# A change to a kernel

A Trainium2 kernel in raw Bass. Each change is traced through the code before it is run; then its result is given, and at the end why.

## The inputs

From the reference program:

~~~python
D_MODEL = 1024
BATCH = 1
SEQ = 512
DEPTH = 1
HEAD_DIM = 64
N_DIFF_HEADS = 4
DIFF_V_DIM = 2 * HEAD_DIM
N_SB_HEADS = 8
DIFF_QK_WIDTH = N_DIFF_HEADS * 2 * HEAD_DIM
DIFF_V_WIDTH = N_DIFF_HEADS * DIFF_V_DIM
SB_WIDTH = N_SB_HEADS * HEAD_DIM
MIX_WIDTH = DIFF_V_WIDTH + SB_WIDTH
QKV_WIDTH = 2 * DIFF_QK_WIDTH + DIFF_V_WIDTH + 3 * SB_WIDTH
QKV_SPLITS = (DIFF_QK_WIDTH, 2 * DIFF_QK_WIDTH, 2 * DIFF_QK_WIDTH + DIFF_V_WIDTH,
              2 * DIFF_QK_WIDTH + DIFF_V_WIDTH + SB_WIDTH,
              2 * DIFF_QK_WIDTH + DIFF_V_WIDTH + 2 * SB_WIDTH)
D_FF = 2816
CONV_WIDTH = 3
N_BUCKETS = 32
MAX_DISTANCE = 128
Q_BLOCK = 128
RMS_EPS = 1e-6
MIX_WIDTH_2 = D_MODEL
NSA_HEADS = MIX_WIDTH_2 // 2 // HEAD_DIM
NSA_KV_HEADS = 2
SWA_HEADS = MIX_WIDTH_2 // 2 // HEAD_DIM
SWA_KV_HEADS = 2
CMP_BLOCK = 32
CMP_STRIDE = 16
CMP_HIDDEN = 256
SEL_BLOCK = 64
SEL_TOPK = 16
SEL_Q_CHUNK = 64
NSA_WINDOW = 512
SWA_WINDOW = 128
BAND_BLOCK = 128
N_NSA_BRANCHES = 3
def setup_inputs(seed=0):
    out = dict(first_inputs(seed))
    for name, value in second_inputs(seed + 1).items():
        if name != "x":
            out[name + "_2"] = value
    return out
def setup_inputs(seed=0):
    import zlib
    import numpy as np
    out = dict(_drawn_inputs(seed))
    spreads = {}
    factors = {'lambda_q1': 3.721,
     'lambda_k1': 2.7,
     'lambda_q2': 64.0,
     'conv_b': 6.533,
     'cmp_k_pos_2': 27.021,
     'cmp_k_b1_2': 64.0,
     'cmp_v_b1_2': 21.551,
     'swa_sinks_2': 6.992}
    for name, (base, spread) in spreads.items():
        noise = np.random.default_rng([zlib.crc32(name.encode()), seed]).standard_normal(out[name].shape)
        drawn = base * np.exp(spread * noise) if base else spread * noise
        out[name] = jnp.asarray(drawn.astype(out[name].dtype))
    for name, factor in factors.items():
        out[name] = (out[name] * factor).astype(out[name].dtype)
    return out
~~~

## The kernel

This version passes the check below. Parts that the changes do not touch are left out, as marked.

~~~python
from contextlib import ExitStack
import math
import numpy as np
import concourse.bass as bass
from concourse import mybir
F32 = mybir.dt.float32
F32R = mybir.dt.float32r
I32 = mybir.dt.int32
ALU = mybir.AluOpType
ACT = mybir.ActivationFunctionType
AX_X = mybir.AxisListType.X
P = 128
T = 512
TB = T // P
D = 1024
KC = D // P
HD = 64
# ... lines 18 to 20 left out
RING = 6
AHEAD = RING - 1
DEEP = 4
EPS = 1e-6
LAM_INIT = 0.8 - 0.6 * math.exp(-0.3 * 0)
SCALE = HD ** -0.5
# ... lines 27 to 29 left out
N_DIFF, N_SB, N_NSA, N_SWA = 4, 8, 8, 8
CMP_BLOCK, CMP_STRIDE, CMP_HID = 32, 16, 256
NCMP = (T - CMP_BLOCK) // CMP_STRIDE + 1
# ... lines 33 to 83 left out
def fill2_unit(name):
    return U_FILL2 + FILL2_TASKS.index(name)
# ... lines 86 to 107 left out
    runs = [(b, b, b) for b in range(exact)]
# ... lines 109 to 113 left out
        at = d[large == b]
# ... lines 115 to 117 left out
def build(nc, weights, x_t, params, rows, table_t, bias_line, out_t):
    with ExitStack() as top:
        def sem(name):
            return top.enter_context(nc.semaphore(name))
        def sb(name, shape, dtype=F32, ctx=top):
            return ctx.enter_context(nc.sbuf_tensor(name, shape, dtype))
        row = sb("row", [P, N_ROW])
        epsc = sb("epsc", [P, 1])
        rcol = sb("rcol", [P, TB])
        sb("gap0", [P, 8])
        w_hi = sb("w_hi", [P, RING, UNIT], F32R)
        with ExitStack() as scope:
            stage = sb("stage", [P, RING, UNIT], ctx=scope)
# ... lines 131 to 138 left out
        gates = sb("gates", [P, TB, 3 * N_NSA])
# ... lines 140 to 143 left out
        with ExitStack() as scope:
            Y2 = sb("Y2", [P, KC, T], ctx=scope)
        H_hi = sb("H_hi", [P, KC, T], F32R)
        H_lo = sb("H_lo", [P, KC, T], F32R)
        with ExitStack() as scope:
            A = sb("A", [P, FC, T], ctx=scope)
            A_hi = sb("A_hi", [P, DEEP, T], F32R, scope)
            A_lo = sb("A_lo", [P, DEEP, T], F32R, scope)
            conv = sb("conv", [P, 2, 2, T], ctx=scope)
        with ExitStack() as scope:
            with ExitStack() as inner:
                kp_hi_flat = sb("kp_hi", [P, 2 * T], F32R, inner)
                kp_lo_flat = sb("kp_lo", [P, 2 * T], F32R, inner)
            L1 = sb("L1", [P, 2, T], ctx=scope)
            scratch = sb("scratch", [P, 2 * T], ctx=scope)
            with ExitStack() as inner:
                C_hi = sb("C_hi", [P, 8, T], F32R, inner)
                with ExitStack() as part:
                    C = sb("C", [P, 8, T], ctx=part)
                C_lo = sb("C_lo", [P, 8, T], F32R, inner)
            with ExitStack() as inner:
                K_hi = sb("K_hi", [P, 2, T], F32R, inner)
                with ExitStack() as part:
                    K_f = sb("K_f", [P, 2, T], ctx=part)
                K_lo = sb("K_lo", [P, 2, T], F32R, inner)
                QF = sb("QF", [P, 6, T], ctx=inner)
                B_hi = sb("B_hi", [P, T], F32R, inner)
                with ExitStack() as part:
                    B_f = sb("B_f", [P, T], ctx=part)
                B_lo = sb("B_lo", [P, T], F32R, inner)
                Q_hi = sb("Q_hi", [P, 2, T], F32R, inner)
                Q_lo = sb("Q_lo", [P, 2, T], F32R, inner)
            with ExitStack() as inner:
                T_hi = sb("T_hi", [P, KC, T], F32R, inner)
            QK = sb("QK", [P, 16, T], ctx=scope)
            V = sb("V", [P, 2, TB, T], ctx=scope)
            O = sb("O", [P, TB, D], ctx=scope)
            with ExitStack() as inner:
                T_lo = sb("T_lo", [P, KC, T], F32R, inner)
            strip = sb("strip", [P, 8, T], ctx=scope)
            L0 = sb("L0", [P, 2, T], ctx=scope)
            ident_r = sb("ident_r", [P, P], F32R, scope)
            mask_r = sb("mask_r", [P, P], F32R, scope)
            cdist = sb("cdist", [P, P], ctx=scope)
            vc = sb("vc", [P, 2, HD], ctx=scope)
            kcT = sb("kcT", [P, 32], ctx=scope)
            hid = sb("hid", [P, 2, 2, 2 * NCMP], ctx=scope)
        W, WT = sq, tmp
        line = O[0:N_DIFF, 0, 0:LINE]
        kpair = V[:, 1, 0:2, :]
        def as_windows(t):
            return t[:, 0:16 * 2 * NCMP].rearrange("p (j n) -> p j n", j=16)
        kp_hi, kp_lo = as_windows(kp_hi_flat), as_windows(kp_lo_flat)
        kp = as_windows(scratch)
        def LM(m, n):
            return (L0, L1)[m][:, n % 2, :]
        def hidden(s):
            return QF[0:2 * NCMP, 0, s * CMP_HID:(s + 1) * CMP_HID]
        HOME2 = {"ks": K_f[:, 0, :], "kw": K_f[:, 1, :], "kb": B_f[:, :], "kc": QF[:, 0, :], "vc": QF[:, 1, :]}
        for r in range(4):
            HOME2[f"q{r}"], HOME2[f"qb{r}"] = QF[:, 2 + r, :], QF[:, 1 + r, :]
        def cmp_L(g):
            return L1[:, g, :]
        def cmp_PT(h):
            return scratch[:, bass.ts(h, P)]
        def swa_strip(h):
            home = V[:, 1, h // 2, :]
            return home[:, (h % 2) * 256:(h % 2 + 1) * 256]
        PS = top.enter_context(nc.psum_tensor("PS", [P, 8, T], F32))
        def pc(name, k, n=1):
            a, _ = PARAMS[name]
            return par[:, a + k:a + k + n]
        loaded = [sem(f"loaded{i}") for i in range(RING)]
        hi_done = sem("hi_done")
        lo_done = sem("lo_done")
        unit_done = sem("unit_done")
        x_loaded = [sem(f"x_loaded{i}") for i in range(4)]
        x0_loaded, w0_loaded, w0_hi, w0_lo, gain_loaded = map(sem, ("x0_loaded", "w0_loaded", "w0_hi", "w0_lo", "gain_loaded"))
# ... lines 222 to 239 left out
        def wait_unit(eng, u):
            done, count = unit_end[u]
            eng.wait_ge(done, count)
# ... lines 243 to 279 left out
        STAT = 6
# ... lines 281 to 284 left out
        def dve_add(dve, n, k):
# ... lines 286 to 288 left out
            dve.tensor_tensor(n.total, sq[:, 0, :] if k == 1 else n.total, sq[:, k % 2, :],
                              ALU.add).then_inc(n.added, 1)
        def pe_stat(pe, n):
            pe.wait_ge(n.added, n.adds)
            mm = pe.matmul(PS[:, STAT, :], ones[:, :], n.total, start=True, stop=n.fold)
            if not n.fold:
                pe.wait_ge(n.squared, KC)
                mm = pe.matmul(PS[:, STAT, :], ones[:, :], sq[:, (KC - 1) % 2, :], start=False, stop=True)
            mm.then_inc(norm_summed, 1)
# ... lines 298 to 305 left out
        def act_fold(act, n, k):
            n.wait_ready(act, k)
            act.activation(H_hi[:, k, :], X[:, k, :], ACT.Copy, scale=pc(n.name, k)).then_inc(n.hi, 1)
# ... lines 309 to 317 left out
        def dve_norm(dve, n, wait=True):
# ... lines 319 to 337 left out
        def dve_post(dve, n):
            dve.wait_ge(norm_inverse, n.at)
            for k in range(KC):
                if k >= 2:
                    dve.wait_ge(n.x_done, k - 1)
                dve.scalar_tensor_tensor(out=tmp[:, k % 2, :], in0=n.place(k), scalar=pc(n.name, k),
                                         in1=rstd[:, :], op0=ALU.mult, op1=ALU.mult).then_inc(n.scaled, 1)
                dve.wait_ge(n.scaled, k + 1)
                dve.tensor_tensor(X[:, k, :], X[:, k, :], tmp[:, k % 2, :], ALU.add).then_inc(n.x_done, 1)
# ... lines 347 to 351 left out
        def pe_chunk(pe, slot, bank, hi=H_hi, lo=H_lo):
# ... lines 353 to 370 left out
        def act_hi(act, u):
            if u < N_UNITS:
                slot = u % RING
                act.wait_ge(loaded[slot], 16 * (u // RING + 1))
                act.activation(w_hi[:, slot, :], stage[:, slot, :], ACT.Copy).then_inc(hi_done, 1)
        def act_next(act, u):
            act_hi(act, u + AHEAD)
        zs = sem("zs")
# ... lines 379 to 387 left out
        def pe_ffn(pe, inst, u_up, u_dn, norm):
# ... lines 389 to 391 left out
            for u in range(4, 2 * FC):
                pe.wait_ge(lo_done, u_up + u + 1)
                if u >= 6 and u % 2 == 0:
                    pe.wait_ge(zs, z0 + u - 4)
                pe_chunk(pe, (u_up + u) % RING, pair_bank(u // 2) + u % 2)
            for f in range(FC - 2):
# ... lines 398 to 400 left out
                for at, m in enumerate(FIRST_ORDER if f == 0 else range(KC)):
                    if f == 0 and at in (2, 4, 6):
                        pe.wait_ge(zs, z0 + 2 * FC - 6 + at)
                    mm = split_matmul(pe, PS[:, m, :], slot, bass.ts(m, P), A_hi[:, f % DEEP, :], A_lo[:, f % DEEP, :],
                                      f == 0, False)
                mm.then_inc(unit_done, 1)
            pe.wait_ge(lo_done, u_dn + FC)
            for m in LAST_ORDER[inst]:
                for f in (FC - 2, FC - 1):
                    if m == LAST_ORDER[inst][0]:
                        pe.wait_ge(a_lo_done, inst * FC + f + 1)
                    mm = split_matmul(pe, PS[:, m, :], (u_dn + f) % RING, bass.ts(m, P), A_hi[:, f % DEEP, :],
                                      A_lo[:, f % DEEP, :], False, f == FC - 1)
                mm.then_inc(y_done[inst], 1)
        def act_ffn(act, inst, u_up, u_dn, convolved):
            g0 = inst * FC
            def split(f):
# ... lines 418 to 420 left out
                act.activation(A_hi[:, f % DEEP, :], A[:, f, :], ACT.Copy).then_inc(a_hi_done, 1)
            def gate(n):
# ... lines 423 to 426 left out
                else:
                    act.wait_ge(zs, 2 * (g0 + n) + 1)
                    act.activation(conv[:, i, 0, :], conv[:, i, 0, :], ACT.Silu).then_inc(gated, 1)
            for n in range(FC):
# ... lines 431 to 434 left out
                if convolved:
                    act.wait_ge(zs, 2 * (g0 + n) + 2)
# ... lines 437 to 451 left out
        def dve_ffn(dve, inst, u_up, u_dn, convolved):
            g0 = inst * FC
            def gate(n):
                dve.wait_ge(zs, 2 * (g0 + n) + 2)
# ... lines 456 to 458 left out
                dve.tensor_tensor(A[:, n, :], conv[:, n % 2, 0, :], conv[:, n % 2, 1, :], ALU.mult).then_inc(prod, 1)
# ... lines 460 to 463 left out
            for n in range(FC):
# ... lines 465 to 472 left out
                for j in range(2):
                    dve.tensor_tensor(z[j], PS[:, pair_bank(n) + j, :], rstd[:, :], ALU.mult).then_inc(zs, 1)
# ... lines 475 to 479 left out
                if convolved:
                    def tap(back, j):
                        c = pc("conv_w", (2 * (2 - back) + j) * FC + n)
                        y = conv[:, i, j, back:T]
                        dve.scalar_tensor_tensor(out=y, in0=z[j][:, 0:T - back], scalar=c, in1=y,
                                                 op0=ALU.mult, op1=ALU.add).then_inc(conv_step, 1)
# ... lines 486 to 508 left out
        def half_maps(q, k, m, i, k0, nk):
            rows = slice(m * HD, (m + 1) * HD)
            return [(a[rows, bass.ts(i, P)], b[rows, k0:k0 + nk]) for a in q for b in k]
# ... lines 512 to 514 left out
        for p, (kind, c) in enumerate(GROUPS1):
            q, k = chunk1(2 * p), chunk1(2 * p + 1)
            groups1.append(len(items1))
            for i in range(TB):
                k0, nk, s0 = full(i)
                if kind == "diff":
                    item(items1, kind="diff", i=i, keys=(k0, nk), group=p,
                         maps=[half_maps(q, k, m, i, k0, nk) for m in range(2)],
                         bias=strip[:, c, s0:s0 + nk],
                         v=[V[:, 0, kb, bass.ts(c, P)] for kb in range(nk // P)],
                         out=O[:, i, bass.ts(c, P)])
                else:
                    for m in range(2):
                        h = 2 * c + m
                        item(items1, kind="sb", i=i, keys=(k0, nk), group=p,
                             maps=[half_maps(q, k, m, i, k0, nk)],
                             v=[V[:, 1, kb, bass.ts(h, HD)] for kb in range(nk // P)],
                             out=O[:, i, T + h * HD:T + (h + 1) * HD])
        for p in range(8):
            c, q = p % 4, queries2(p)
            groups2.append(len(items2))
            for i in range(TB):
                if p < 4:
                    k0, nk, s0 = full(i)
                    for branch in range(2):
                        k = keys2(("ks", "kw")[branch])
                        for g in range(2):
                            h = 4 * g + c
                            item(items2, kind="soft", i=i, keys=(k0, nk), group=p,
                                 maps=[half_maps(q, k, g, i, k0, nk)],
                                 bias=strip[:, h, s0:s0 + nk],
                                 v=[V[:, 0, kb, branch * P + g * HD:branch * P + (g + 1) * HD] for kb in range(nk // P)],
                                 out=O[:, i, bass.ts(h, HD)], add=(branch == 1),
                                 gate=gates[:, i, 3 * h + 1 + branch:3 * h + 2 + branch], sink=None)
                else:
                    k0, nk = max(i - 1, 0) * P, min(i + 1, 2) * P
                    k = keys2("kb")
                    for g in range(2):
                        h = 4 * g + c
                        item(items2, kind="soft", i=i, keys=(k0, nk), group=p,
                             maps=[half_maps(q, k, g, i, k0, nk)],
                             bias=swa_strip(h)[:, 256 - nk:256],
                             v=[V[:, 0, k0 // P + kb, 2 * P + g * HD:2 * P + (g + 1) * HD] for kb in range(nk // P)],
                             out=O[:, i, T + h * HD:T + (h + 1) * HD], add=False, gate=None,
# ... lines 559 to 570 left out
        class Attn:
            def __init__(self, name, items, groups, scale):
                self.name, self.items, self.groups, self.scale = name, items, groups, scale
                self.preps = []
                self.prep_hi = sem(f"{name}_prep_hi")
                self.prep_lo = sem(f"{name}_prep_lo")
                self.hooks = {"pe0": {}, "pe": {}, "act0": {}, "act": {}, "dve0": {}, "dve": {}}
                self.qk_done = sem(f"{name}_qk_done")
                self.s_read = sem(f"{name}_s_read")
                self.pre_done = sem(f"{name}_pre_done")
                self.exp_done = sem(f"{name}_exp_done")
                self.comb = sem(f"{name}_comb")
                self.turned = sem(f"{name}_turned")
                self.wt_ready = sem(f"{name}_wt_ready")
                self.pv_done = sem(f"{name}_pv_done")
                self.o_done = sem(f"{name}_o_done")
        at1 = Attn("at1", items1, groups1, 1.0)
        at2 = Attn("at2", items2, groups2, SCALE)
# ... lines 589 to 595 stand in the diff
                self.hi, self.lo = parts
                self.n = len(a.preps)
                a.preps.append(self)
            def act_split(self, act):
                if self.free_after:
                    act.wait_ge(self.a.qk_done, self.free_after)
                act.wait_ge(qk_evac[0 if self.a is at1 else 1], self.evac)
                act.activation(self.hi, self.src, ACT.Copy).then_inc(self.a.prep_hi, 1)
            def dve_split(self, dve):
                dve.wait_ge(self.a.prep_hi, self.n + 1)
                dve.tensor_tensor(self.lo, self.src, self.hi.bitcast(F32), ALU.subtract).then_inc(self.a.prep_lo, 1)
        def hook(a, engine, step, what):
            a.hooks[engine].setdefault(step, []).append(what)
        for ci in range(16):
            Prep(at1, C[:, ci % 8, :], chunk1(ci), ci + 1, ci // 2)
        def dve_chunk(dve, ci):
# ... lines 612 to 615 left out
            dve.scalar_tensor_tensor(out=q.src, in0=PS[:, CHUNK_BANK[ci], :], scalar=1.0 if ci % 2 else SCALE,
                                     in1=rstd[:, :], op0=ALU.mult, op1=ALU.mult).then_inc(qk_evac[0], 1)
        for ci in range(4, 16):
            at = filled(FILL1, 24 * (ci - 3)) + 1
            hook(at1, "dve0", at, lambda dve, ci=ci: dve_chunk(dve, ci))
            hook(at1, "act", at, at1.preps[ci].act_split)
            hook(at1, "act", at, lambda act, ci=ci: act_next(act, chunk_unit(ci)))
            hook(at1, "dve0", at + 2, at1.preps[ci].dve_split)
        def prep2(name, parts, group, free_after=0):
            return Prep(at2, HOME2[name], parts, EVAC2.index(name) + 1, group, free_after)
        ks_, kw_ = prep2("ks", keys2("ks"), 0), prep2("kw", keys2("kw"), 0)
        q0 = prep2("q0", queries2(0), 0)
        for p in range(1, 8):
# ... lines 629 to 632 left out
            hook(at2, "act", step, q.act_split)
            hook(at2, "dve0", step + 2, q.dve_split)
            if p == 3:
                kb_ = prep2("kb", keys2("kb"), 4)
                step = filled(FILL2, fill2_steps("kb")) + 1
                hook(at2, "act", step, kb_.act_split)
                hook(at2, "dve0", step + 2, kb_.dve_split)
        def dve_evac2(dve, name):
            if name == "qb0":
                dve.wait_ge(cm["raw"], 128)
            elif name == "qb1":
                dve.wait_ge(cm["s"], 2)
            u = fill2_unit(name) if name in FILL2_TASKS else U_MIX + MIX_FIRST.index(name)
            wait_unit(dve, u)
            dve.tensor_tensor(HOME2[name], PS[:, BANK2.get(name, 6), :], rstd[:, :], ALU.mult).then_inc(qk_evac[1], 1)
        for e, name in enumerate(FILL2_TASKS):
            at = filled(FILL2, fill2_steps(name)) + 1
            hook(at2, "act", at, lambda act, u=U_FILL2 + e: act_next(act, u))
            if name in MIX_AT:
                hook(at2, "dve0", at, lambda dve, name=name: dve_evac2(dve, name))
        hook(at1, "pe0", 2, lambda pe: pe.wait_ge(v_ready[0], 2 * TB))
        hook(at1, "dve0", groups1[1], lambda dve: dve.wait_ge(strips_done[0], 17))
        hook(at2, "pe0", 2, lambda pe: pe.wait_ge(v_ready[1], TB))
        v_ready = [sem("v_ready1"), sem("v_ready2")]
        strips_done = [sem("strips_done1"), sem("strips_done2")]
        def pe_attn(pe, a, fill=None, per_item=()):
# ... lines 659 to 662 left out
            for n in range(len(items) + 3):
# ... lines 664 to 670 left out
                if it is not None and (it.kind == "diff" or n % 2 == 0):
                    pair = [it] if it.kind == "diff" else [it, items[n + 1]]
                    maps = [(x, m) for x in pair for m in range(len(x.maps))]
                    if it.map0 >= 2:
                        pe.wait_ge(a.s_read, it.map0 - 1)
                    for y in range(4):
                        for x, m in maps:
                            q, k = x.maps[m][y]
                            mm = pe.matmul(PS[:, x.bank[m], 0:x.nk], q, k, start=(y == 0),
                                           stop=(y == 3 and x.kind != "sb"))
                            if y == 3 and (x.kind == "soft" or m == 1):
                                mm.then_inc(a.qk_done, 1)
# ... lines 683 to 687 left out
                if 2 <= n < len(items) + 2:
# ... lines 689 to 692 left out
                    for kb in range(it.nk // P):
                        mm = pe.transpose(PS[:, T_PS + it.n % 2, bass.ts(kb, P)], W[:, it.n % 2, bass.ts(kb, P)], ident[:, :])
                    mm.then_inc(a.turned, 1)
                run_fill(late)
                if n >= 3:
# ... lines 698 to 701 left out
                    for kb in range(it.nk // P):
                        mm = pe.matmul(PS[:, PV_PS, 0:it.dv], WT[:, it.n % 2, bass.ts(kb, P)], it.v[kb],
                                       start=(kb == 0), stop=(kb == it.nk // P - 1))
                    mm.then_inc(a.pv_done, 1)
                for what in a.hooks["pe"].get(n, []):
                    what(pe)
        def act_attn(act, a, link, after):
            items = a.items
            for n in range(len(items) + 2):
# ... lines 711 to 743 left out
                if n >= 2:
# ... lines 745 to 748 left out
                    act.activation(WT[:, it.n % 2, 0:it.nk], PS[:, T_PS + it.n % 2, 0:it.nk], ACT.Copy).then_inc(a.wt_ready, 1)
                for what in a.hooks["act"].get(n, []):
                    what(act)
        def dve_attn(dve, a, link, after):
            items = a.items
            for n in range(len(items) + 4):
                if n >= 4:
                    it = items[n - 4]
                    dve.wait_ge(a.pv_done, it.n + 1)
                    pv = PS[:, PV_PS, 0:it.dv]
                    if it.kind == "soft" and it.add:
                        dve.wait_ge(a.o_done, it.n)
                        dve.scalar_tensor_tensor(out=it.out, in0=pv, scalar=it.st[:, 6:7], in1=it.out,
                                                 op0=ALU.mult, op1=ALU.add).then_inc(a.o_done, 1)
                    elif it.kind != "sb":
                        dve.tensor_scalar(it.out, pv, it.st[:, 6:7], None, ALU.mult).then_inc(a.o_done, 1)
                    else:
                        dve.tensor_copy(it.out, pv).then_inc(a.o_done, 1)
# ... lines 767 to 791 left out
                if 1 <= n < len(items) + 1:
# ... lines 793 to 796 left out
                    elif it.kind == "diff":
# ... lines 798 to 805 left out
                        dve.scalar_tensor_tensor(out=W[:, it.n % 2, 0:it.nk], in0=z1, scalar=it.st[:, 7:8], in1=z0,
                                                 op0=ALU.mult, op1=ALU.add).then_inc(a.comb, 1)
# ... lines 808 to 822 left out
        def pe_turn1(pe, b, g):
# ... lines 824 to 826 left out
            elif g < 4:
                pe.wait_ge(cm["used"], TB)
            else:
                pe.wait_ge(at2.o_done, groups2[6] if g < 6 else len(items2))
# ... lines 831 to 834 left out
            for i in range(TB):
                mm = pe.transpose(PS[:, bank, bass.ts(i, P)], O[:, i, bass.ts(k, P)], ident[:, :])
                if i == TB - 1:
                    mm.then_inc(o_turned[b], 1)
# ... lines 839 to 842 left out
        def act_turn1(act, b, g):
            act.wait_ge(o_turned[b], g + 1)
            act.activation(turned(b, g)[0], PS[:, 6 + g % 2, :], ACT.Copy).then_inc(o_hi[b], 1)
# ... lines 846 to 850 left out
        def pe_wo1(pe, b, j, groups):
            u = (U_WO, U_WO2)[b] + j
            for g in groups:
# ... lines 854 to 856 left out
                for x, (w, h) in enumerate(((w_hi, hi), (w_hi, lo), (w_lo, hi))):
                    mm = pe.matmul(PS[:, j, :], w[:, u % RING, cols], h, start=(g == 0 and x == 0),
                                   stop=(g == 7 and x == 2))
                    if g == 7 and x == 2:
                        mm.then_inc(unit_done, 1)
                    yield
        def pe_chunk_steps(pe, u, bank):
            pe.wait_ge(lo_done, u + 1)
            for k in range(KC):
                for x, (w, h) in enumerate(((w_hi, H_hi), (w_hi, H_lo), (w_lo, H_hi))):
                    mm = pe.matmul(PS[:, bank, :], w[:, u % RING, bass.ts(k, P)], h[:, k, :],
                                   start=(k == 0 and x == 0), stop=(k == KC - 1 and x == 2))
                    if k == KC - 1 and x == 2:
                        mm.then_inc(unit_done, 1)
# ... lines 871 to 885 left out
        def pe_mlp(pe, name):
            s, t = name[4] == "v", int(name[5])
            u = fill2_unit(name)
            if t == 0:
                pe.wait_ge(cm["kp_lo"], s + 1)
                if s == 1:
                    pe.wait_ge(cm["mlp"], 1)
                else:
                    pe.wait_ge(qk_evac[1], EVAC2.index("vc") + 1)
            pe.wait_ge(lo_done, u + 1)
            o = PS[0:2 * NCMP, 7, 0:CMP_HID]
            for j4 in range(4):
# ... lines 898 to 902 left out
                mm = pe.matmul(o, kp_lo[:, j, :], w_hi[:, u % RING, cols], start=False, stop=(j == 15))
                if j4 == 3:
                    mm.then_inc(unit_done, 1)
                yield
        def pe_fill2(pe):
            for name in FILL2_TASKS:
# ... lines 909 to 913 left out
                elif name == "vc":
                    pe.wait_ge(v_ready[1], TB)
# ... lines 916 to 945 left out
        def pool_heads(pool, run):
            done_to = HEAD_RUNS[0][0]
            for p in range(8):
# ... lines 949 to 952 left out
                pool.tensor_tensor(z, cols, cols, ALU.mult).then_inc(head_sq, 1)
# ... lines 954 to 956 left out
                if heads == 1:
# ... lines 958 to 961 left out
                    pool.tensor_tensor(x, x, r, ALU.mult).then_inc(head_mul, 1)
                    pool.wait_ge(head_mul, 2 * p + 1)
                    pool.tensor_tensor(x, x, g, ALU.mult).then_inc(head_mul, 1)
                    pool.wait_ge(head_mul, 2 * p + 2)
                else:
# ... lines 967 to 969 left out
                    pool.tensor_tensor(x, x, r, ALU.mult).then_inc(head_mul, 1)
                    pool.wait_ge(head_mul, 2 * p + 1)
                    pool.tensor_tensor(x, x, g, ALU.mult).then_inc(head_mul, 1)
                    pool.wait_ge(head_mul, 2 * p + 2)
                pool.sem_inc(o_ready, 1)
        def dve_head(p):
            def what(dve):
                _, heads, _ = head_group(p)
                dve.wait_ge(head_sq, p + 1)
                dve.tensor_reduce(small[:, 16:16 + heads * TB], scratch[:, 0:T].rearrange(
                    "p (n d) -> p n d", n=heads * TB), AX_X, ALU.add).then_inc(head_sum, 1)
            return what
        def act_head(p):
            def what(act):
                _, heads, _ = head_group(p)
                act.wait_ge(head_sum, p + 1)
                a, r = small[:, 16:16 + heads * TB], small[:, 24:24 + heads * TB]
                act.activation(r, a, ACT.Ln, bias=epsc[:, 0:1], scale=heads / P).then_inc(head_ln, 1)
                act.wait_ge(head_ln, p + 1)
                act.activation(r, r, ACT.Exp, scale=-0.5).then_inc(head_root, 1)
            return what
        for p in range(7):
            at = groups1[p + 1] + 6
            hook(at1, "dve", at, dve_head(p))
            hook(at1, "act", min(at + 1, len(items1) + 1), act_head(p))
        for g in range(6):
            at = filled(FILL1, 24 * 12 + 4 * (g + 1)) + 1
            hook(at1, "act0", at, lambda act, g=g: act_turn1(act, 0, g))
            hook(at1, "dve0", at + 1, lambda dve, g=g: dve_turn1(dve, 0, g))
        rcol_turned = sem("rcol_turned")
        rcol_done = sem("rcol_done")
        def pe_rcol(pe, n):
            pe.wait_ge(norm_inverse, n.at)
            for tb in range(TB):
                mm = pe.transpose(PS[:, STAT, bass.ts(tb, P)], rstd[:, bass.ts(tb, P)], ident[:, :])
            mm.then_inc(rcol_turned, 1)
        def dve_rcol(dve, b):
            dve.wait_ge(rcol_turned, b + 1)
            dve.tensor_copy(rcol[:, :], PS[:, STAT, :].rearrange("p (b c) -> p b c", b=TB)[:, :, 0]).then_inc(rcol_done, 1)
# ... lines 1009 to 1011 left out
        def dve_windows(s):
            def what(dve):
                dve.wait_ge(cm["raw"], 64 * (s + 1))
                if s == 1:
                    wait_unit(dve, fill2_unit("cmp_k3"))
                win = bass.AP(tensor=kpair.tensor, offset=kpair.offset,
                              ap=[kpair.ap[0], [2, 16], [T, 2], [CMP_STRIDE, NCMP]])
                pos = pc("pos_k" if s == 0 else "pos_v", 0, 16).unsqueeze(2).unsqueeze(3).to_broadcast([P, 16, 2, NCMP])
                dve.tensor_tensor(kp.rearrange("p j (g c) -> p j g c", g=2), win, pos, ALU.add).then_inc(cm["kp"], 1)
            return what
        def act_windows(s):
            def what(act):
                act.wait_ge(cm["kp"], s + 1)
                act.activation(kp_hi, kp, ACT.Copy).then_inc(cm["kp_hi"], 1)
            return what
        def dve_windows_lo(s):
            def what(dve):
                dve.wait_ge(cm["kp_hi"], s + 1)
                dve.tensor_tensor(kp_lo, kp, kp_hi.bitcast(F32), ALU.subtract).then_inc(cm["kp_lo"], 1)
            return what
        def act_hidden(s):
            def what(act):
                act.wait_ge(cm["raw"], 64)
                wait_unit(act, fill2_unit(("cmp_k3", "cmp_v3")[s]))
                act.activation(hidden(s), PS[0:2 * NCMP, 7, 0:CMP_HID], ACT.Copy).then_inc(cm["mlp"], 1)
            return what
        def pe_hidden(pe):
            pe.wait_ge(cm["mlp"], 2)
            for s in range(2):
                for half in range(2):
                    at = s * CMP_HID + half * P
                    mm = pe.transpose(PS[:, 7, at:at + 2 * NCMP], hidden(s)[:, bass.ts(half, P)],
                                      ident[0:2 * NCMP, 0:2 * NCMP])
            mm.then_inc(cm["pre_t"], 1)
        def act_gelu(act):
            act.wait_ge(cm["pre_t"], 1)
            for s in range(2):
                for half in range(2):
                    at = s * CMP_HID + half * P
                    act.activation(hid[:, s, half, :], PS[:, 7, at:at + 2 * NCMP], ACT.Gelu_apprx_tanh,
                                   bias=pc("b1_k" if s == 0 else "b1_v", half)).then_inc(cm["hid"], 1)
            act.preload_act_table_set("natural_log_exp_and_others")
        def pe_second(pe):
            pe.wait_ge(cm["hid"], 4)
            for g in range(2):
                for half in range(2):
                    pe.matmul(PS[g * HD:(g + 1) * HD, 7, P:P + NCMP], pc("w2_k", half * HD, HD),
                              hid[:, 0, half, g * NCMP:(g + 1) * NCMP], start=(half == 0), stop=(half == 1))
            for i in range(4):
                for g in range(2):
                    for half in range(2):
                        mm = pe.matmul(PS[32 * i:32 * i + NCMP, 7, g * HD:(g + 1) * HD],
                                       hid[:, 1, half, g * NCMP:(g + 1) * NCMP], pc("w2_v", half * HD, HD),
                                       start=(half == 0), stop=(half == 1))
            mm.then_inc(cm["kv"], 1)
        def act_second(act):
            act.wait_ge(cm["kv"], 1)
            act.activation(kcT[:, 0:NCMP], PS[:, 7, P:P + NCMP], ACT.Copy).then_inc(cm["kv_sb"], 1)
# ... lines 1070 to 1108 stand in the diff
        def act_cmp_exp(g):
            def what(act):
                act.wait_ge(cm["l"], g + 1)
                act.activation(cmp_L(g), cmp_L(g), ACT.Exp, scale=SCALE).then_inc(cm["e"], 1)
            return what
        def dve_cmp_probs(g):
            def what(dve):
                mx = small[:, 32:48]
                dve.wait_ge(cm["e"], g + 1)
                dve.tensor_reduce(mx, cmp_logits(g), AX_X, ALU.add).then_inc(cm["zz"], 1)
                dve.wait_ge(cm["zz"], 4 * g + 1)
                dve.tensor_scalar(mx, mx, 0.5, None, ALU.max).then_inc(cm["zz"], 1)
                dve.wait_ge(cm["zz"], 4 * g + 2)
                dve.reciprocal(mx, mx).then_inc(cm["zz"], 1)
                dve.wait_ge(cm["zz"], 4 * g + 3)
                gv = gates[:, :, 12 * g:12 * g + 12].rearrange("p i (r b) -> p r i b", b=3)[:, :, :, 0]
                m4 = mx.rearrange("p (r i) -> p r i", i=4)
                dve.tensor_tensor(m4, m4, gv, ALU.mult).then_inc(cm["zz"], 1)
                dve.wait_ge(cm["zz"], 4 * g + 4)
                dve.tensor_tensor(cmp_logits(g), cmp_logits(g), mx.unsqueeze(2).to_broadcast([P, 16, NCMP]),
                                  ALU.mult).then_inc(cm["p"], 1)
            return what
        def pe_cmp_turn(g):
            def what(pe):
                pe.wait_ge(cm["p"], g + 1)
                pe.wait_ge(cm["l"], 2)
                if g == 1:
                    pe.wait_ge(cm["pt"], 1)
                for r in range(4):
                    mm = pe.transpose(PS[:, 7, bass.ts(r, P)], cmp_L(g)[:, bass.ts(r, P)], ident[:, :])
                mm.then_inc(cm["t"], 1)
            return what
        def act_cmp_turn(g):
            def what(act):
# ... lines 1143 to 1164 stand in the diff
            for h in range(4):
                dve.tensor_scalar(swa_strip(h), swa_strip(h + 4), 16.0, None, ALU.mult).then_inc(swa_done, 1)
        hook(at2, "dve0", groups2[4], lambda dve: dve.wait_ge(swa_done, 4))
        hook(at2, "dve", filled(FILL2, fill2_steps("q3")) + 4, dve_swa_late)
        for s, at in ((0, filled(FILL2, fill2_steps("kc")) + 5), (1, filled(FILL2, fill2_steps("cmp_k3")) + 2)):
            hook(at2, "dve", at, dve_windows(s))
            hook(at2, "act", at + 1, act_windows(s))
            hook(at2, "dve", at + 2, dve_windows_lo(s))
        for s in range(2):
            hook(at2, "act0", filled(FILL2, fill2_steps(("cmp_k3", "cmp_v3")[s])) + 1, act_hidden(s))
        at = filled(FILL2, fill2_steps("cmp_v3")) + 2
        hook(at2, "pe", at, pe_hidden)
# ... lines 1177 to 1194 stand in the diff
            hook(at2, "dve0", at + 1, lambda dve, g=g: dve_turn1(dve, 1, g))
        @block.sync
        def _(sp):
            def load(u0, u1):
                for u in range(u0, u1):
                    if u >= RING:
                        wait_unit(sp, u - RING)
                    sp.dma_start(stage[:, u % RING, :], weights[ORDER[u]]).then_inc(loaded[u % RING], 16)
            first = weights[ORDER[0]]
            sp.dma_start(stage[:, 0, 0:T], first[:, 0:T]).then_inc(w0_loaded, 16)
            sp.dma_start(stage[:, 0, T:UNIT], first[:, T:UNIT]).then_inc(loaded[0], 16)
            load(1, 2)
            for pair in range(1, 4):
                sp.dma_start(X[:, 2 * pair:2 * pair + 2, :], x_t[:, 2 * pair:2 * pair + 2, :]).then_inc(x_loaded[pair], 16)
                if pair < 3:
                    load(pair + 1, pair + 2)
            sp.dma_start(par[:, KC:], params[:, KC:]).then_inc(par_loaded, 16)
            sp.dma_start(tab[:, :], table_t).then_inc(tab_loaded, 16)
            sp.dma_start(row[:, :], rows.to_broadcast([P, N_ROW])).then_inc(row_loaded, 16)
            load(4, fill2_unit("kc") + RING)
            sp.wait_ge(qk_evac[1], EVAC2.index("kc") + 1)
            for s in range(2):
                if s == 1:
                    load(fill2_unit("kc") + RING, fill2_unit("vc") + RING + 1)
                    sp.wait_ge(cm["kp"], 1)
                    sp.wait_ge(qk_evac[1], EVAC2.index("vc") + 1)
                for g in range(2):
                    src = QF[g * HD:(g + 1) * HD, s, :]
                    sp.dma_start(kpair[0:HD, g, :], src).then_inc(cm["raw"], 16)
                    sp.dma_start(kpair[HD:P, g, 0:T - 1], src[:, 1:T]).then_inc(cm["raw"], 16)
            load(fill2_unit("vc") + RING + 1, N_UNITS)
# ... lines 1226 to 1230 left out
        def _(pool):
# ... lines 1232 to 1265 left out
            dist, cd = L1[:, 0, :], L1[:, 1, 0:P]
# ... lines 1267 to 1270 left out
            pool.tensor_copy(dist, di).then_inc(const_done, 1)
            pool.tensor_copy(cd, ci).then_inc(const_done, 1)
            pool.wait_ge(const_done, 12)
            pool.affine_select(out=WT[:, 1, 0:256], in_=dist[:, 256:512], compare_op=ALU.is_ge, fill=FAR,
# ... lines 1275 to 1278 left out
            pool.affine_select(out=dist, in_=dist, compare_op=ALU.is_ge, fill=FAR,
# ... lines 1280 to 1286 left out
        def _(act):
# ... lines 1288 to 1298 left out
            act.activation(w_hi[:, 0, 0:T], stage[:, 0, 0:T], ACT.Copy).then_inc(w0_hi, 1)
# ... lines 1300 to 1302 left out
            act.activation(w_hi[:, 0, T:UNIT], stage[:, 0, T:UNIT], ACT.Copy).then_inc(hi_done, 1)
# ... lines 1304 to 1346 left out
            for j in range(KC):
                wait_unit(act, U_WO + j)
                act_square(act, n_attn_post, j, PS[:, j, :])
                if j < KC - 1:
                    act.activation(QK[:, j, :], PS[:, j, :], ACT.Copy).then_inc(n_attn_post.ready, 1)
# ... lines 1352 to 1361 left out
            for k, m in enumerate(LAST_ORDER[0]):
                act.wait_ge(y_done[0], k + 1)
                act_square(act, n_ffn_post, k, PS[:, m, :])
                if m in MOVED:
                    act.activation(Y2[:, m, :], PS[:, m, :], ACT.Copy).then_inc(y_moved, 1)
# ... lines 1367 to 1394 left out
            act.wait_ge(v_ready[1], TB)
# ... lines 1396 to 1412 left out
        def _(pe):
# ... lines 1414 to 1441 left out
            pe.wait_ge(v_ready[0], TB)
# ... lines 1443 to 1474 left out
        def _(dve):
# ... lines 1476 to 1488 left out
            for m in range(2):
                a = row[:, ROW_LAM + 2 * m * HD:ROW_LAM + (2 * m + 1) * HD]
                b = row[:, ROW_LAM + (2 * m + 1) * HD:ROW_LAM + (2 * m + 2) * HD]
                dve.tensor_tensor_reduce(out=tmp[:, 0, m * HD:(m + 1) * HD], in0=a, in1=b, scale=1.0, scalar=0.0, op0=ALU.mult,
                                         op1=ALU.add, accum_out=small[:, 2 + m:3 + m]).then_inc(lam_e, 1)
# ... lines 1494 to 1501 left out
            dve.tensor_scalar(gain, gain, 1.0 - LAM_INIT, None, ALU.mult).then_inc(gain_ready, 1)
# ... lines 1503 to 1513 left out
            for tb in range(TB):
                dve.tensor_scalar(V[:, 0, tb, :], PS[:, 2 + tb, :], rcol[:, tb:tb + 1], None, ALU.mult).then_inc(v_ready[0], 1)
# ... lines 1516 to 1538 left out
            def residual(inst, norm, k):
                dve.wait_ge(y_done[inst], k + 1)
                dve.scalar_tensor_tensor(out=X[:, k, :], in0=PS[:, k, :], scalar=0.5, in1=X[:, k, :],
                                         op0=ALU.mult, op1=ALU.add).then_inc(norm.ready, 1)
# ... lines 1543 to 1569 left out
            for j in range(KC + 1):
                if j < KC:
                    wait_unit(dve, U_WO2 + j)
                    dve.tensor_tensor(X[:, j, :], X[:, j, :], PS[:, j, :], ALU.add).then_inc(n_ffn2.ready, 1)
# ... lines 1574 to 1582 left out
            for k in range(KC):
                dve.scalar_tensor_tensor(out=Y2[:, k, :], in0=X[:, k, :], scalar=pc("final", k),
                                         in1=rstd[:, :], op0=ALU.mult, op1=ALU.mult).then_inc(n_final.scaled, 1)
def kernel(**inp):
# ... lines 1587 to 1630 left out
    rows = np.concatenate([np.asarray(inp[n]).reshape(-1) for n in (
# ... lines 1632 to 1645 left out
~~~

## The check

Each version is built for the chip and then run in the instruction-level simulator with its race detector on. The run must end, and the outputs must be finite and agree with the reference within bounds. A version can fail by a data race, a semaphore race, a deadlock, NaN or inf, wrong values, a read of memory that it has not written, or a refusal by the build. The simulator fills memory that was never written with NaN and refuses most reads of bytes that still belong to an earlier tile.

## Change 1, to the kernel above

~~~diff
--- before.py
+++ after.py
@@ -589,7 +589,7 @@
         qk_evac = [sem("qk_evac1"), sem("qk_evac2")]
         T_PS, PV_PS = 3, 5
         cm = {k: sem("cm_" + k) for k in (
-            "raw", "kp", "kp_hi", "kp_lo", "mlp", "pre_t", "hid", "kv", "kv_sb", "z", "zz", "s", "l", "e", "p", "t", "pt", "pv", "used")}
+            "raw", "kp", "kp_hi", "kp_lo", "mlp", "pre_t", "hid", "kv", "kv_sb", "blank", "z", "zz", "s", "l", "e", "p", "t", "pt", "pv", "used")}
         class Prep:
             def __init__(self, a, src, parts, evac, group, free_after=0):
                 self.a, self.src, self.evac, self.group, self.free_after = a, src, evac, group, free_after
@@ -1070,39 +1070,49 @@
             for i in range(4):
                 act.activation(vc[32 * i:32 * i + NCMP, :, :], PS[32 * i:32 * i + NCMP, 7, 0:2 * HD].rearrange(
                     "p (g d) -> p g d", g=2), ACT.Copy).then_inc(cm["kv_sb"], 1)
-        def pe_cmp_s(g, r):
+        def pe_cmp_s(half):
             def what(pe):
-                if r == 0:
-                    pe.wait_ge(cm["kv_sb"], 5)
-                    if g == 1:
-                        pe.wait_ge(cm["l"], 1)
-                for i in range(TB):
-                    mm = pe.matmul(PS[:, 7, r * P + i * 32:r * P + i * 32 + NCMP],
-                                   QF[g * HD:(g + 1) * HD, 2 + r, bass.ts(i, P)], kcT[g * HD:(g + 1) * HD, 0:NCMP],
-                                   start=True, stop=True)
-                if r == 3:
-                    mm.then_inc(cm["s"], 1)
+                pe.wait_ge(cm["kv_sb"], 5)
+                if half == 1:
+                    pe.wait_ge(cm["z"], 4)
+                for r in (2 * half, 2 * half + 1):
+                    for i in range(TB):
+                        for g in range(2):
+                            at, rows = g * 2 * P + (r % 2) * P + i * 32, slice(g * HD, (g + 1) * HD)
+                            mm = pe.matmul(PS[:, 7, at:at + NCMP], QF[rows, 2 + r, bass.ts(i, P)], kcT[rows, 0:NCMP],
+                                           start=True, stop=True)
+                mm.then_inc(cm["s"], 1)
             return what
         def cmp_logits(g):
             return cmp_L(g).rearrange("p (h c) -> p h c", c=32)[:, :, 0:NCMP]
-        def dve_cmp_logits(g):
+        def dve_cmp_blank(g):
             def what(dve):
-                dve.wait_ge(cm["s"], g + 1)
+                wait_unit(dve, fill2_unit("cmp_v3"))
+                dve.memset(cmp_L(g), 0.0).then_inc(cm["blank"], 1)
+            return what
+        def dve_cmp_logits(half):
+            def what(dve):
+                dve.wait_ge(cm["s"], half + 1)
+                dve.wait_ge(cm["blank"], 2)
                 dist = cdist[:, :].rearrange("p (i c) -> p i c", i=4)
-                z = cmp_L(g).rearrange("p (h i c) -> p h i c", h=4, i=4)
-                zs = PS[:, 7, :].rearrange("p (h i c) -> p h i c", h=4, i=4)
+                zs = PS[:, 7, :].rearrange("p (g r i c) -> p g r i c", g=2, r=2, i=4)
+                for g in range(2):
+                    z = cmp_L(g).rearrange("p (h i c) -> p h i c", h=4, i=4)
+                    for r in (2 * half, 2 * half + 1):
+                        f = -2.0 ** (-8.0 * (4 * g + r + 1) / N_NSA) / SCALE
+                        dve.scalar_tensor_tensor(out=z[:, r, :, 0:NCMP], in0=dist[:, :, 0:NCMP], scalar=f,
+                                                 in1=zs[:, g, r % 2, :, 0:NCMP], op0=ALU.mult, op1=ALU.add).then_inc(cm["z"], 1)
+            return what
+        def dve_cmp_shift(g):
+            def what(dve):
                 mx = small[:, 32:48]
-                dve.memset(cmp_L(g), 0.0).then_inc(cm["z"], 1)
-                dve.wait_ge(cm["z"], 7 * g + 1)
-                for r in range(4):
-                    f = -2.0 ** (-8.0 * (4 * g + r + 1) / N_NSA) / SCALE
-                    dve.scalar_tensor_tensor(out=z[:, r, :, 0:NCMP], in0=dist[:, :, 0:NCMP], scalar=f,
-                                             in1=zs[:, r, :, 0:NCMP], op0=ALU.mult, op1=ALU.add).then_inc(cm["z"], 1)
-                dve.wait_ge(cm["z"], 7 * g + 5)
+                dve.wait_ge(cm["z"], 8 + 2 * g)
+                if g == 1:
+                    dve.wait_ge(cm["l"], 1)
                 dve.tensor_reduce(mx, cmp_logits(g), AX_X, ALU.max).then_inc(cm["z"], 1)
-                dve.wait_ge(cm["z"], 7 * g + 6)
+                dve.wait_ge(cm["z"], 8 + 2 * g + 1)
                 dve.tensor_scalar(mx, mx, MASKED / SCALE, None, ALU.max).then_inc(cm["z"], 1)
-                dve.wait_ge(cm["z"], 7 * g + 7)
+                dve.wait_ge(cm["z"], 8 + 2 * g + 2)
                 dve.tensor_tensor(cmp_logits(g), cmp_logits(g), mx.unsqueeze(2).to_broadcast([P, 16, NCMP]),
                                   ALU.subtract).then_inc(cm["l"], 1)
             return what
@@ -1143,22 +1153,22 @@
                 act.wait_ge(cm["t"], g + 1)
                 act.activation(scratch[:, bass.ts(g, T)], PS[:, 7, :], ACT.Copy).then_inc(cm["pt"], 1)
             return what
-        def pe_cmp_pv(i, part):
+        def pe_cmp_pv(pair):
             def what(pe):
                 pe.wait_ge(cm["pt"], 2)
-                if i >= 1:
-                    pe.wait_ge(cm["used"], i)
-                for h in range(4 * part, 4 * part + 4):
-                    mm = pe.matmul(PS[:, 7, bass.ts(h, HD)], cmp_PT(h)[32 * i:32 * i + NCMP, :],
-                                   vc[32 * i:32 * i + NCMP, h // 4, :], start=True, stop=True)
-                if part == 1:
-                    mm.then_inc(cm["pv"], 1)
+                if pair >= 1:
+                    pe.wait_ge(cm["used"], pair)
+                for h in (2 * pair, 2 * pair + 1):
+                    for i in range(TB):
+                        at, rows = i * P + (h % 2) * HD, slice(32 * i, 32 * i + NCMP)
+                        mm = pe.matmul(PS[:, 7, at:at + HD], cmp_PT(h)[rows, :], vc[rows, h // 4, :], start=True, stop=True)
+                mm.then_inc(cm["pv"], 1)
             return what
-        def dve_cmp_add(i):
+        def dve_cmp_add(pair):
             def what(dve):
-                dve.wait_ge(cm["pv"], i + 1)
-                o = O[:, i, 0:T]
-                dve.tensor_tensor(o, PS[:, 7, :], o, ALU.add).then_inc(cm["used"], 1)
+                dve.wait_ge(cm["pv"], pair + 1)
+                o = O[:, :, bass.ts(pair, P)]
+                dve.tensor_tensor(o, PS[:, 7, :].rearrange("p (i c) -> p i c", i=TB), o, ALU.add).then_inc(cm["used"], 1)
             return what
         def dve_swa_late(dve):
             dve.wait_ge(cm["kp"], 2)
@@ -1177,18 +1187,19 @@
         hook(at2, "act", at + 1, act_gelu)
         hook(at2, "pe", at + 3, pe_second)
         hook(at2, "act", at + 4, act_second)
+        for half in range(2):
+            hook(at2, "dve", at + 3 + half, dve_cmp_blank(half))
+            hook(at2, "pe", at + 5 + 3 * half, pe_cmp_s(half))
+            hook(at2, "dve", at + 6 + 3 * half, dve_cmp_logits(half))
         for g in range(2):
-            for r in range(4):
-                hook(at2, "pe", at + 5 + 3 * g + r // 2, pe_cmp_s(g, r))
-            hook(at2, "dve", at + 7 + 3 * g, dve_cmp_logits(g))
-            hook(at2, "act", at + 8 + 3 * g, act_cmp_exp(g))
-            hook(at2, "dve", at + 9 + 3 * g, dve_cmp_probs(g))
-            hook(at2, "pe", at + 12 + 3 * g, pe_cmp_turn(g))
-            hook(at2, "act", at + 13 + 3 * g, act_cmp_turn(g))
-        for i in range(4):
-            for part in range(2):
-                hook(at2, "pe", at + 18 + 2 * i, pe_cmp_pv(i, part))
-            hook(at2, "dve", at + 19 + 2 * i, dve_cmp_add(i))
+            hook(at2, "dve", at + 10 + g, dve_cmp_shift(g))
+            hook(at2, "act", at + 11 + g, act_cmp_exp(g))
+            hook(at2, "dve", at + 12 + g, dve_cmp_probs(g))
+            hook(at2, "pe", at + 14 + 2 * g, pe_cmp_turn(g))
+            hook(at2, "act", at + 15 + 2 * g, act_cmp_turn(g))
+        for pair in range(4):
+            hook(at2, "pe", at + 18 + 2 * pair, pe_cmp_pv(pair))
+            hook(at2, "dve", at + 19 + 2 * pair, dve_cmp_add(pair))
         for g in range(6):
             at = filled(FILL2, fill2_steps("qb3") + 4 * (g + 1)) + 1
             hook(at2, "act0", at, lambda act, g=g: act_turn1(act, 1, g))
~~~

### Trace

1. Hunks in order.
 - `cm` gains semaphore `blank`.
 - `pe_cmp_s(g, r)` becomes `pe_cmp_s(half)`. It covers PSUM bank 7, `QF` and `kcT`, waits on `kv_sb` and `z`, and increments `s`.
 - The memset of `cmp_L(g)` moves to `dve_cmp_blank(g)`. The logits are written per half into both `cmp_L(0)` and `cmp_L(1)`. The max and subtract move to `dve_cmp_shift(g)`, on `small[:, 32:48]`, with `z` and `l`.
 - `pe_cmp_pv(pair)` and `dve_cmp_add(pair)` go by head pair, through bank 7, `scratch`, `vc` and `O`, with `pv` and `used`.
 - The hooks are rescheduled.

2. Blank memset. `kp_hi_flat` ([P, 2T]) was freed before `L1` ([P, 2, T]) was allocated, so `L1` takes the same bytes. Could `memset(cmp_L(g), 0.0)` hit windows that the MLP still reads? Its line is `wait_unit(dve, fill2_unit("cmp_v3"))`, and `pe_mlp` increments `unit_done` on that unit's last matmul (`j4 == 3`), the last reader of `kp_hi`. The memsets sit at `at + 3` and `at + 4`, and the logits at `at + 6` wait `blank >= 2`. Both the overwrite and the read after write are covered.

3. Counts of `z`. Half 0 does g 0,1 times r 0,1, giving 4. Half 1 does r 2,3, giving 8. `dve_cmp_shift(0)` waits 8, its reduce gives 9, it waits 9, its max gives 10, it waits 10, and the subtract gives `l` = 1. Shift(1) waits 10 and `l >= 1`, then reaches 11 and 12, and the subtract gives `l` = 2. Each wait equals the sum of all earlier increments on one engine, so the counts agree.

4. Bank 7 between PE and DVE in the logits. Half 0 fills columns g\*256 + (r%2)\*128 + i\*32 .. +31: g=0, r=0, i=0 at 0; g=1, r=1, i=3 at 480..510. All lie inside 512. The view `(g r i c)` with sizes 2, 2, 4, 32 matches them. Half 1 waits `z >= 4`, which is the last read of half 0. Half 0 waits `kv_sb >= 5`, after ACT's reads of `pe_second`'s output. PE does not write under a DVE reader here. Shapes [P, 4, 31] match `dist`.

5. PE against PE in the same bank. First trip of `pe_cmp_s(0)`: r=0, i=0, g=0 takes operands on partitions 0..63 and writes `PS[:, 7, 0:31]`. The next instruction, g=1, takes partitions 64..127 and writes `PS[:, 7, 256:287]`. Nothing waits between them, and the increment comes only after the loop. Are these one row tile? The stationary and moving operands start at partition 0 and then at 64, so they are row groups 0–1 and 2–3, two row tiles.
 The Trainium skill, "PSUM — Partial Sum Buffer", says different row tiles may not access one PSUM bank at the same time, that software must keep them apart, and that two such writes of one tiling mode into one bank and quadrant raise the collision, disjoint addresses included. "TensorE: Matmul & The Clock Gate" says such tiles run concurrently, with starts about 4 ns apart. Completing in program order does not separate the writes.
 Both outputs span all four quadrants. Middle trip r=0, i=2: columns 64 and 320, again rows 0..63 then 64..127. Last trip r=1, i=3: columns 224 and 480, the same pattern. Every adjacent pair alternates.

6. Did the removed code separate them? Old `pe_cmp_s(g, r)` kept g fixed, with g=1 behind `pe.wait_ge(cm["l"], 1)`, reached only after DVE had consumed group 0. That separation is gone and `z >= 4` replaces it only between halves. The attention maps also alternate row halves, but through `x.bank[m]`, one bank per map; the bank assignment is left out. Step 5 is a real loss of ordering.

7. `pe_cmp_pv(pair)`. Pair 0, h=0: i=0 uses rows 0..30 to columns 0..63; i=1 uses rows 32..62 to columns 128..191; i=2 rows 64..94 to 256; i=3 rows 96..126 to 384. These are four row tiles into bank 7 with no wait. Old code held i fixed and waited `used >= i` before the next. Pair 3, h=7, i=3 writes 448..511, inside the bank. The same conflict occurs a second time, with 64 columns per matmul.

8. `mx` reuse. Shift(1) at `at + 11` reads `mx` in its subtract (`l` = 2). `dve_cmp_probs(0)` at `at + 12` writes `mx` after waiting only `e >= 1`, which needs just `l >= 1`. Is that overwrite ordered with the read? No printed semaphore does it; only DVE queue order and unseen attention lines stand between. The Trainium skill gives strict FIFO and a drain for VectorE, so the value is probably intact, but a strict race detector may object. This stays possible.

9. `mx` in the other direction: probs(0) ends with `p`, and probs(1) at `at + 13` writes `mx` after `e >= 2`, without waiting `p >= 1`. It too rests on queue order and unseen attention lines. Exp(0) on `cmp_L(0)` follows `l >= 1`, exp(1) follows `l >= 2`, and both data chains hold.

10. Turns. `pe_cmp_turn(0)` writes bank 7 after `p >= 1` and `l >= 2`. Half 1's bank reads finished before `z` = 8, which precedes `l`. Turn(1) waits `pt >= 1`. `pe_cmp_pv(0)` waits `pt >= 2`. All covered.

11. `dve_cmp_add(pair)`. The output `O[:, :, bass.ts(pair, P)]` and the PSUM view are both [P, 4, 128]. `used` ends at 4, which is what `pe_turn1`'s `used >= TB` needs. Pair 1 now needs heads 2,3 for all i at `at + 21`; head 3's first write for i=3 is item 60, evacuated at step 64. `FILL2` and so `at` are left out, so whether `at + 21` falls late enough cannot be told.

12. Deadlock. Hooks at `at+5` (PE), `at+6` (DVE), `at+8` (PE), `at+9` (DVE), `at+10` (shift), `at+11` (exp) and `at+12` (probs) run forward. `qb1` waits `s >= 2`, whose producer sits at `at + 8` as before. No cycle appears in the printed lines.

13. Weighing. The interleaved row tiles into bank 7 (step 5) occur in every schedule, are met first, and repeat in step 7. The `mx` reuse would be the same class. The `O` timing comes later and is unproven. The forecast is a PSUM bank conflict between matmuls of different row tiles, reported in `pe_cmp_s(0)`. The remaining doubt is whether the simulator models two PE writes as able to collide.

Verdict before the run: it fails with a data race (chance of passing: 20 in 100).

### Result

The version failed with a data race.

~~~text
PsumBankConflict: PSUM bank conflict (core 0): PE WRITE(PS) and the earlier PE WRITE(PS) both use PSUM bank 7, partitions 0-31, and nothing orders them: the earlier instruction is PE instruction #5470 and engine PE is only synchronized with PE instructions through #5452. PSUM collision: two Tensor Engine matmuls from different row tiles (stationary operands at SBUF partitions 0 and 64, tiling mode 64x128) write the same PSUM bank quadrant (partitions 0-127 and 0-127) without ordering. The PE array runs different row tiles of one tiling mode concurrently; on trn2 this is NRT error 1004 (PSUM_COLLISION) at 4 or more fp32 columns per matmul and silently wrong sums at 1-2 columns.
Prior Instruction I-10115 :  PE Matmult wait:S[cm_kv_sb]>=5 out=[dt.float32@PS_set+3584:[[4096, 128], [1, 31]]] in=[dt.float32@kcT_set:[[32, 64], [1, 31]], dt.float32@QF_set+1024:[[3072, 64], [1, 128]]] start_tensor_calc=True stop_tensor_calc=True tile_size=(64, 128) tile_position=(0, 0) 
Current Instruction I-10116 :  PE Matmult out=[dt.float32@PS_set+3840:[[4096, 128], [1, 31]]] in=[dt.float32@kcT_set+2048:[[32, 64], [1, 31]], dt.float32@QF_set+197632:[[3072, 64], [1, 128]]] start_tensor_calc=True stop_tensor_calc=True tile_size=(64, 128) tile_position=(64, 0) 
~~~

## Trying a fix

Step 5 found this fault: PE writes bank 7 at byte 3584 for `g` 0 and 3840 for `g` 1, from row tiles 0 and 64. Step 7 has the same slip in `pe_cmp_pv`. Here each change of row tile between two writes to bank 7 that nothing else orders needs a PE wait on the previous tile's last matmul, or an explicit drain.

~~~diff
--- before.py
+++ after.py
@@ -590,5 +590,5 @@
         T_PS, PV_PS = 3, 5
         cm = {k: sem("cm_" + k) for k in (
-            "raw", "kp", "kp_hi", "kp_lo", "mlp", "pre_t", "hid", "kv", "kv_sb", "blank", "z", "zz", "s", "l", "e", "p", "t", "pt", "pv", "used")}
+            "raw", "kp", "kp_hi", "kp_lo", "mlp", "pre_t", "hid", "kv", "kv_sb", "blank", "tile", "z", "zz", "s", "l", "e", "p", "t", "pt", "pv", "used")}
         class Prep:
             def __init__(self, a, src, parts, evac, group, free_after=0):
@@ -1076,7 +1076,10 @@
                 if half == 1:
                     pe.wait_ge(cm["z"], 4)
-                for r in (2 * half, 2 * half + 1):
-                    for i in range(TB):
-                        for g in range(2):
+                for g in range(2):
+                    if g == 1:
+                        mm.then_inc(cm["tile"], 1)
+                        pe.wait_ge(cm["tile"], half + 1)
+                    for r in (2 * half, 2 * half + 1):
+                        for i in range(TB):
                             at, rows = g * 2 * P + (r % 2) * P + i * 32, slice(g * HD, (g + 1) * HD)
                             mm = pe.matmul(PS[:, 7, at:at + NCMP], QF[rows, 2 + r, bass.ts(i, P)], kcT[rows, 0:NCMP],
@@ -1159,6 +1162,9 @@
                 if pair >= 1:
                     pe.wait_ge(cm["used"], pair)
-                for h in (2 * pair, 2 * pair + 1):
-                    for i in range(TB):
+                for i in range(TB):
+                    if i >= 1:
+                        mm.then_inc(cm["tile"], 1)
+                        pe.wait_ge(cm["tile"], 2 + 3 * pair + i)
+                    for h in (2 * pair, 2 * pair + 1):
                         at, rows = i * P + (h % 2) * HD, slice(32 * i, 32 * i + NCMP)
                         mm = pe.matmul(PS[:, 7, at:at + HD], cmp_PT(h)[rows, :], vc[rows, h // 4, :], start=True, stop=True)
~~~

Row tiles now change only behind a `tile` wait, counted 1 and 2 in the logits and 3 to 14 over four pairs; `z` and `used` order the halves and pairs. The counts of `s` and `pv` stay. PE waits only for its own issued matmuls, so no cycle arises. The risks are one more semaphore and step 11: pair 1 at `at + 21` may precede head 3's last write, which would give wrong values. The `mx` order on DVE stays that of change 1. Chance of passing: 66 in 100.

The patched version passed the check.

The run confirms that no row tiles collide in either function and that the values agree; the patched version was not run on a chip. It cures the fault and gives up the row tiles' overlap. The half and pair grouping stays. The cause calls 3584 and 3840 bytes, but they count elements: in `PS`, `[P, 8, T]` of `F32`, bank 7 starts at 7·512 = 3584. No run tested either hunk alone.

## Why change 1 failed

The deciding rule is in the message and the Trainium skill's "PSUM — Partial Sum Buffer": unordered matmuls of different row tiles of one tiling mode may not write one bank quadrant. Before the change, `cm["l"]` >= 1 stood between the groups, and `cm["used"]` >= `i` between the row blocks of the value product. A chip would be harmed: 31 columns exceed the 4 from which error 1004 is given. The failing version was not run on a chip.

The trace in hindsight. Step 5 decided it. Step 7's second conflict, in `pe_cmp_pv`, was not reached by the failing run; the patched version orders it too.

Steps 2 and 12 each hold a false statement. Step 2 calls the unit's last matmul the last reader of `kp_hi`; the printed one reads `kp_lo`, but matmuls complete in program order, so the step's conclusion stands. Step 12 says "whose producer sits at `at + 8` as before". The old second increment came with g=1, r=3, at `at + 5 + 3 + 1` = `at + 9`; only the new one is at `at + 8`.

Step 13's doubt whether two PE writes can collide in the simulator is settled: they can. The `mx` reuse of steps 8 and 9 stands in the patched version, with the unseen attention lines still between, and the checker accepts it; that settles nothing about a chip. The timing in step 11 rested on left-out lines. The patched version keeps the hooks and its values agree, so `at + 21` falls late enough here. Step 6's bank remark and step 12's deadlock check also rested on left-out lines.

To carry over. When a change reorders matmuls so that one PSUM bank receives several operand row ranges, check the start partitions of every pair of them that no wait or drain orders, adjacent or not: different row tiles of one tiling mode writing the same bank quadrant need a wait or an explicit drain between them, even at disjoint columns.
